# A change to a kernel

A Trainium2 kernel in raw Bass. Each change is traced through the code before it is run; then its result is given, and at the end why.

## The inputs

From the reference program:

~~~python
D_MODEL = 1024
BATCH = 1
SEQ = 1024
DEPTH = 1
CHUNK = 64
D_MIX = D_MODEL
RWKV_HEADS = 8
RWKV_HEAD_DIM = 64
RWKV_WIDTH = RWKV_HEADS * RWKV_HEAD_DIM
DECAY_RANK = 64
A_RANK = 64
GATE_RANK = 128
GN_EPS = 64e-5
ATTN_HEADS = 8
ATTN_HEAD_DIM = 64
ATTN_WIDTH = ATTN_HEADS * ATTN_HEAD_DIM
IDX_HEADS = 8
IDX_DIM = 64
MAX_TOPK = 256
Q_BLOCK = 64
REL_BUCKETS = 32
REL_MAX_DISTANCE = 128
D_FF = 4 * D_MODEL
PLE_DIM = 256
NORM_EPS = 1e-6
LN_EPS = 1e-6
NEG_INF = -1e30
RWKV_SPLITS = (RWKV_WIDTH, DECAY_RANK, RWKV_WIDTH, RWKV_WIDTH, A_RANK, GATE_RANK)
RWKV_COLS = sum(RWKV_SPLITS)
DSA_SPLITS = (ATTN_WIDTH, ATTN_WIDTH, ATTN_WIDTH, IDX_HEADS * IDX_DIM, IDX_DIM, IDX_HEADS)
DSA_COLS = sum(DSA_SPLITS)
IN_COLS = RWKV_COLS + DSA_COLS
kernel_name = 'hybrid_rwkv7_dsa_stream_block'
_drawn_inputs = setup_inputs
def setup_inputs(seed: int = 0) -> dict:
    key = jax.random.key(seed)
    ks = iter(jax.random.split(key, 32))
    nrm = lambda shape, s: jax.random.normal(next(ks), shape, jnp.float32) * s
    gain = lambda shape: 1.0 + nrm(shape, 0.05)
    H, N = RWKV_HEADS, RWKV_HEAD_DIM
    return {
        'x': nrm((BATCH, SEQ, D_MODEL), 1.0),
        'p': nrm((DEPTH, BATCH, SEQ, PLE_DIM), 1.0),
        'w_in': nrm((DEPTH, D_MODEL, IN_COLS), D_MODEL ** -0.5),
        'shift_mu': jax.random.uniform(next(ks), (DEPTH, RWKV_COLS), jnp.float32),
        'rwkv_w0': nrm((DEPTH, RWKV_WIDTH), 1.0) - 1.0,
        'rwkv_w2': nrm((DEPTH, DECAY_RANK, RWKV_WIDTH), 0.5 * DECAY_RANK ** -0.5),
        'rwkv_a0': nrm((DEPTH, RWKV_WIDTH), 0.1),
        'rwkv_a2': nrm((DEPTH, A_RANK, RWKV_WIDTH), 0.5 * A_RANK ** -0.5),
        'rwkv_g2': nrm((DEPTH, GATE_RANK, RWKV_WIDTH), GATE_RANK ** -0.5),
        'rwkv_k_k': 0.85 + nrm((DEPTH, RWKV_WIDTH), 0.05),
        'rwkv_k_a': 1.0 + nrm((DEPTH, RWKV_WIDTH), 0.05),
        'rwkv_r_k': nrm((DEPTH, H, N), 0.1),
        'rwkv_ln_g': gain((DEPTH, RWKV_WIDTH)),
        'rwkv_ln_b': nrm((DEPTH, RWKV_WIDTH), 0.02),
        'idx_k_ln_g': gain((DEPTH, IDX_DIM)),
        'idx_k_ln_b': nrm((DEPTH, IDX_DIM), 0.02),
        'rel_bias': nrm((REL_BUCKETS, ATTN_HEADS), 0.5),
        'w_out': nrm((DEPTH, D_MIX, D_MODEL), D_MIX ** -0.5),
        'w_ffn1': nrm((DEPTH, D_MODEL, D_FF), D_MODEL ** -0.5),
        'w_ffn2': nrm((DEPTH, D_FF, D_MODEL), D_FF ** -0.5),
        'w_ple': nrm((DEPTH, PLE_DIM, D_MODEL), PLE_DIM ** -0.5),
        'w_ple_gate': nrm((DEPTH, D_MODEL, D_MODEL), D_MODEL ** -0.5),
        'norm_mix_pre': gain((DEPTH, D_MODEL)),
        'norm_mix_post': gain((DEPTH, D_MODEL)),
        'norm_ffn_pre': gain((DEPTH, D_MODEL)),
        'norm_ffn_post': gain((DEPTH, D_MODEL)),
        'norm_ple_pre': gain((DEPTH, D_MODEL)),
        'norm_ple_post': gain((DEPTH, D_MODEL)),
    }
def setup_inputs(seed=0):
    import zlib
    import numpy as np
    out = dict(_drawn_inputs(seed))
    spreads = {}
    factors = {'rwkv_k_k': 19.687,
     'rwkv_ln_b': 4.167,
     'idx_k_ln_g': 2.935,
     'idx_k_ln_b': 19.26,
     'norm_ple_pre': 5.697}
    for name, (base, spread) in spreads.items():
        noise = np.random.default_rng([zlib.crc32(name.encode()), seed]).standard_normal(out[name].shape)
        drawn = base * np.exp(spread * noise) if base else spread * noise
        out[name] = __import__('jax').numpy.asarray(drawn.astype(out[name].dtype))
    for name, factor in factors.items():
        out[name] = (out[name] * factor).astype(out[name].dtype)
    return out
~~~

## The kernel

This version passes the check below. Parts that the changes do not touch are left out, as marked.

~~~python
from contextlib import ExitStack
import numpy as np
import concourse.bass as bass
from concourse import mybir
from concourse.alu_op_type import AluOpType as ALU
F32 = mybir.dt.float32
F32R = mybir.dt.float32r
U32 = mybir.dt.uint32
I32 = mybir.dt.int32
ACT = mybir.ActivationFunctionType
AX = mybir.AxisListType
P = 128
SEQ = 1024
D = 1024
KB = D // P
# ... lines 16 to 19 left out
TILES = SEQ // P
CHUNK = 64
HEADS = 8
PAIRS = HEADS // 2
# ... lines 24 to 31 left out
WA_BLK, G_BLK, PAIR_BLK = 0, 1, 2
QI_BLK, KI_BLK, AV_BLK, Q_BLK, AK_BLK = 14, 18, 19, 23, 27
ZBLKS = 31
# ... lines 35 to 45 left out
BWIN = 2 * P
# ... lines 47 to 50 left out
class Scope(ExitStack):
    made = 0
    def __init__(self, nc):
        super().__init__()
        self.nc = nc
        Scope.made += 1
        self.tag = Scope.made
        self.numbers = []
    def sb(self, name, shape, dtype):
        return self.enter_context(self.nc.sbuf_tensor(f"{name}_{self.tag}", shape, dtype))
    def pb(self, name, shape, dtype):
        return self.enter_context(self.nc.psum_tensor(f"{name}_{self.tag}", shape, dtype))
    def sem(self, name):
        if not self.numbers:
            self.callback(self.clear)
        got = self.enter_context(self.nc.semaphore(f"{name}_{self.tag}"))
        self.numbers.append(got.num)
        return got
    def clear(self):
        nums = sorted(self.numbers)
        first = nums[0]
        for a, b in zip(nums, nums[1:] + [None]):
            if b != a + 1:
                self.nc.sync.sem_clear(range(first, a + 1))
                first = b
class Link:
    def __init__(self, eng, sem):
        self.eng, self.sem, self.done, self.base, self.n = eng, sem, 0, 0, 0
# ... lines 79 to 119 left out
def norm_block(nc, src, gain, eps_t, ones, hi=None, lo=None, add_to=None):
    with Scope(nc) as ctx:
# ... lines 122 to 127 left out
        summed = ctx.sem("norm_summed")
        rooted = ctx.sem("norm_rooted")
# ... lines 130 to 136 left out
        def _(act):
            for h in range(NH):
                for k in range(KB):
                    n = h * KB + k
                    if n >= 4:
                        act.wait_ge(summed, n - 3)
                    act.activation(sq[:, n % 4, :], src[:, k, h * HALF:(h + 1) * HALF], ACT.Square).then_inc(squared, 1)
            for h in range(NH):
                act.wait_ge(summed, (h + 1) * KB)
                act.activation(root[:, h, :], sums[:, h, :], ACT.Sqrt, scale=1.0 / D, bias=eps_t[:, 0:1]).then_inc(rooted, 1)
            if hi is not None:
                for n, (h, k) in enumerate(steps):
                    act.wait_ge(scaled, n + 1)
                    act.activation(hi[:, k, h * HALF:(h + 1) * HALF], out[:, n % 4, :], ACT.Copy).then_inc(rounded, 1)
        @block.tensor
        def _(pe):
            for n, (h, k) in enumerate(steps):
                pe.wait_ge(squared, n + 1)
                pe.matmul(sums[:, h, :], ones[:, :], sq[:, n % 4, :], start=(k == 0), stop=(k == KB - 1)).then_inc(summed, 1)
        @block.vector
        def _(dve):
            for h in range(NH):
                dve.wait_ge(rooted, h + 1)
# ... lines 160 to 168 left out
        def _(pool):
            for n, (h, k) in enumerate(steps):
                cut = slice(h * HALF, (h + 1) * HALF)
                if hi is not None:
                    pool.wait_ge(rounded, n + 1)
                    pool.tensor_tensor(lo[:, k, cut], out[:, n % 4, :], hi[:, k, cut].bitcast(F32), ALU.subtract).then_inc(written, 1)
                else:
                    pool.wait_ge(scaled, n + 1)
                    pool.tensor_tensor(add_to[:, k, cut], add_to[:, k, cut], out[:, n % 4, :], ALU.add).then_inc(written, 1)
class Weights:
    def __init__(self, nc, ctx, name):
        self.raw = ctx.sb(f"{name}_raw", [P, 2, KB * P], F32)
        self.hi = [ctx.sb(f"{name}_hi{u}", [P, KB * P], F32R) for u in range(2)]
        self.lo = [ctx.sb(f"{name}_lo{u}", [P, KB * P], F32R) for u in range(2)]
        self.loaded = [ctx.sem(f"{name}_loaded{u}") for u in range(2)]
        self.rounded = ctx.sem(f"{name}_rounded")
        self.split = ctx.sem(f"{name}_split")
        self.multiplied = ctx.sem(f"{name}_multiplied")
    def credit_split(self, pool):
        pool.sem_inc(self.split, 2)
    def credit_multiplied(self, pe):
        pe.sem_inc(self.multiplied, 2)
    def load(self, sp, tile, j, u):
        sp.wait_ge(self.split, j + 1)
        sp.dma_start(self.raw[:, u, :], tile).then_inc(self.loaded[u], 16)
    def round(self, act, j, i, u):
        act.wait_ge(self.loaded[u], i * 16 + 16)
        act.wait_ge(self.multiplied, j + 1)
        act.activation(self.hi[u][:, :], self.raw[:, u, :], ACT.Copy).then_inc(self.rounded, 1)
    def remainder(self, pool, j, u):
        pool.wait_ge(self.rounded, j + 1)
        pool.tensor_tensor(self.lo[u][:, :], self.raw[:, u, :], self.hi[u][:, :].bitcast(F32), ALU.subtract).then_inc(self.split, 1)
def dense(pe, acc, w, u, hi, lo, kblocks, width, m):
    for h in range(NH):
        cut = slice(h * HALF, (h + 1) * HALF)
        for k in range(kblocks):
            col = slice(k * width + m * P, k * width + (m + 1) * P)
            pe.matmul(acc[:, cut], w.hi[u][:, col], hi[:, k, cut], start=(k == 0), stop=False)
            pe.matmul(acc[:, cut], w.hi[u][:, col], lo[:, k, cut], start=False, stop=False)
# ... lines 208 to 220 stand in the diff
            self.w.load(sp, self.io["w_in"][self.first + u], u, u)
    def store(self, sp, j, u, more=True):
        if more:
            self.w.load(sp, self.io["w_in"][j + (self.first + 2)], j + 2, u)
        sp.wait_ge(self.copied, j + 3)
        sp.dma_start(self.zT[j + self.first], self.z[:, u, :]).then_inc(self.stored[u], 16)
    def wait_stored(self, sp, j):
        for u in range(2):
            sp.wait_ge(self.stored[u], 16 * (1 + (j + 2 - u) // 2))
    def multiply(self, pe, j, u):
        pe.wait_ge(self.w.split, j + 3)
        pe.wait_ge(self.copied, j + 1)
        dense(pe, self.acc[:, u, :], self.w, u, *self.h, KB, P, 0).then_inc(self.w.multiplied, 1)
    def credit_copied(self, act):
        act.sem_inc(self.copied, 2)
    def copy(self, act, j, i, u):
        act.wait_ge(self.w.multiplied, j + 3)
        act.wait_ge(self.stored[u], i * 16 + 16)
        act.activation(self.z[:, u, :], self.acc[:, u, :], ACT.Copy).then_inc(self.copied, 1)
# ... lines 240 to 247 left out
def ffn(nc, io, hi, lo, total):
# ... lines 249 to 251 left out
    with Scope(nc) as ctx:
# ... lines 253 to 257 left out
        acc = ctx.pb("ffn_acc", [P, 2, 2, SEQ], F32)
# ... lines 259 to 280 left out
        def _(pe):
            w.credit_multiplied(pe)
            with pe.Fori(0, CHUNKS) as c:
                for n in range(UNITS):
# ... lines 285 to 287 left out
                    if n < CB4:
                        dense(pe, acc[:, u, 0, :], w, u, hi, lo, KB, P, 0).then_inc(w.multiplied, 1)
                    else:
# ... lines 291 to 293 left out
                        dense(pe, acc[:, u, 1, :], w, u, fh, fl, CB4, 2 * P, 1).then_inc(w.multiplied, 1)
        @block.vector
        def _(dve):
            link = Link(dve, own)
            link(dve.memset(total[:, :, :], 0.0))
            dve.sem_inc(read, 2)
            with dve.Fori(0, CHUNKS) as c:
                link.enter(c, 2 * CB4)
                for n in range(UNITS):
                    j, u = c * UNITS + n, n % 2
                    dve.wait_ge(w.multiplied, j + 3)
                    if n < CB4:
                        dve.tensor_scalar(relu[:, :], acc[:, u, 0, :], 0.0, None, ALU.max).then_inc(read, 1)
# ... lines 307 to 309 left out
                        dve.tensor_tensor(fl[:, n, :], sq[:, :], fh[:, n, :].bitcast(F32), ALU.subtract).then_inc(chunk, 1)
                        dve.wait_ge(chunk, c * CB4 + n + 1)
                    else:
                        m = 2 * (n - CB4)
                        dve.tensor_tensor(total[:, m:m + 2, :], total[:, m:m + 2, :], acc[:, u, :, :], ALU.add).then_inc(read, 1)
                        dve.wait_ge(read, j + 3)
                link.leave(2 * CB4, CHUNKS)
def dense_to(nc, src, hi, lo, out):
    with Scope(nc) as ctx:
        w = Weights(nc, ctx, "w_square")
        acc = ctx.pb("square_acc", [P, 2, SEQ], F32)
        copied = ctx.sem("square_copied")
# ... lines 322 to 336 left out
        def _(pe):
            w.credit_multiplied(pe)
            for j, i, u in block_steps(pe, KB):
                pe.wait_ge(w.split, j + 3)
                pe.wait_ge(copied, j + 1)
                dense(pe, acc[:, u, :], w, u, hi, lo, KB, P, 0).then_inc(w.multiplied, 1)
        @block.vector
        def _(dve):
            dve.sem_inc(copied, 2)
            for j, i, u in block_steps(dve, KB):
                dve.wait_ge(w.multiplied, j + 3)
                dve.tensor_copy(out[:, j, :], acc[:, u, :]).then_inc(copied, 1)
def split_rows(nc, src, blocks, hi, lo):
    with Scope(nc) as ctx:
# ... lines 351 to 358 left out
        def _(act):
            act.wait_ge(loaded, 16)
            for k in range(blocks):
                act.activation(hi[:, k, :], raw[:, k, :], ACT.Copy).then_inc(rounded, 1)
# ... lines 363 to 367 left out
def per_layer(nc, io, hi, lo, out):
    PB = PLE // P
    with Scope(nc) as outer:
# ... lines 371 to 376 left out
        with Scope(nc) as ctx:
            w = Weights(nc, ctx, "w_gate")
            gate = ctx.sb("gate", [P, 2, SEQ], F32)
            acc = ctx.pb("gate_acc", [P, 2, 2, SEQ], F32)
# ... lines 381 to 384 left out
            def _(sp):
                for j in range(KB):
                    w.load(sp, io["w_gate"][j], j, j % 2)
            @block.scalar
            def _(act):
                w.round(act, 0, 0, 0)
                for j in range(KB):
                    if j + 1 < KB:
                        w.round(act, j + 1, (j + 1) // 2, (j + 1) % 2)
                    act.wait_ge(w.multiplied, j + 3)
                    if j >= 2:
                        act.wait_ge(read, j - 1)
                    act.activation(gate[:, j % 2, :], acc[:, j % 2, 0, :], ACT.Sigmoid).then_inc(gated, 1)
# ... lines 398 to 403 left out
            def _(pe):
                w.credit_multiplied(pe)
                for j in range(KB):
# ... lines 407 to 411 left out
                    for h in range(NH):
                        cut = slice(h * HALF, (h + 1) * HALF)
                        for k in range(PB):
                            pe.matmul(acc[:, u, 1, cut], wh[:, k, col], ph[:, k, cut], start=(k == 0), stop=False)
                            pe.matmul(acc[:, u, 1, cut], wh[:, k, col], pl[:, k, cut], start=False, stop=False)
                            pe.matmul(acc[:, u, 1, cut], wl[:, k, col], ph[:, k, cut], start=False, stop=(k == PB - 1))
                    dense(pe, acc[:, u, 0, :], w, u, hi, lo, KB, P, 0).then_inc(w.multiplied, 1)
            @block.vector
            def _(dve):
                for j in range(KB):
                    dve.wait_ge(gated, j + 1)
                    dve.tensor_tensor(out[:, j, :], gate[:, j % 2, :], acc[:, j % 2, 1, :], ALU.mult).then_inc(read, 1)
A_T, R_T, B_T, K_T, V_T, BONUS, GATE = range(7)
def project_and_prepare(nc, io, zT, hi, lo, out, rw, ends):
# ... lines 426 to 434 stand in the diff
        rate, a = ctx.sb("decay_rate", [P, SEQ], F32), ctx.sb("a", [P, SEQ], F32)
        csum, before = ctx.sb("rate_sum", [P, SEQ], F32), ctx.sb("rate_sum_before", [P, SEQ], F32)
        e_c = ctx.sb("exp_c", [P, SEQ], F32)
        e_neg, e_before = rate, before
        kk, sq = ctx.sb("kk", [P, SEQ], F32), ctx.sb("kk_squared", [P, SEQ], F32)
        root, inv, mix = sq, sq, diff
        keep = ctx.sb("keep_within_chunk", [P, SEQ], F32)
        same_head = ctx.sb("same_head", [P, P], F32)
        par = ctx.sb("pair_parameters", [P, 8], F32)
        one_less_ka = ctx.sb("one_less_k_a", [P, 1], F32)
        mu_wg = ctx.sb("mu_wg", [P, 2], F32)
# ... lines 446 to 455 stand in the diff
            with eng.Fori(0, PAIRS // 2) as i:
                for e in range(2):
                    first = HEAD + 3 * e
                    yield i * 2 + e, [(i * 6 + first + b, i * 3 + (first + b) // 2, (first + b) % 2) for b in range(4)], i, e
        @block.sync
        def _(sp):
# ... lines 462 to 510 stand in the diff
                act.activation(a[:, :], ps_a[:, :], ACT.Sigmoid, bias=par[:, A0:A0 + 1]).then_inc(gates, 1)
# ... lines 512 to 518 stand in the diff
                act.activation(e_c[:, :], csum[:, :], ACT.Exp, scale=-KAPPA).then_inc(exped, 1)
                act.activation(e_neg[:, :], csum[:, :], ACT.Exp, scale=KAPPA).then_inc(exped, 1)
                act.activation(e_before[:, :], before[:, :], ACT.Exp, scale=-KAPPA).then_inc(exped, 1)
                act.wait_ge(low_rank, p * 3 + 3)
# ... lines 523 to 540 stand in the diff
                    last = pe.matmul(ps[:, cut], lhs, rhs[:, cut], start=True, stop=True)
# ... lines 542 to 549 stand in the diff
                pe.wait_ge(gates, p * 2 + 2)
                both(ps_g, g2[:, :], sg).then_inc(low_rank, 1)
                pe.wait_ge(squares, p + 1)
                both(ps_k, same_head[:, :], sq).then_inc(normed, 1)
                for j, _, u in blocks[1:3]:
                    proj.multiply(pe, j, u)
            for j in range(COUNT - 2, COUNT):
                proj.multiply(pe, j, j % 2)
        @block.gpsimd
        def _(pool):
            v = out[:, V_T, :]
            w.credit_split(pool)
            for j in range(HEAD + 1):
                w.remainder(pool, j, j % 2)
            pool.sem_inc(vmixed, 1)
# ... lines 565 to 571 stand in the diff
                pool.wait_ge(shifted, p * 2 + 1)
                pool.tensor_tensor(v, v, par[:, MU_V:MU_V + 1].broadcast_to([P, SEQ]), ALU.mult).then_inc(shifted, 1)
                pool.wait_ge(shifted, p * 2 + 2)
                pool.tensor_tensor(v, v, zv[:, 1:SEQ + 1], ALU.add).then_inc(vmixed, 1)
                w.remainder(pool, blocks[3][0], blocks[3][2])
            w.remainder(pool, COUNT - 1, (COUNT - 1) % 2)
        @block.vector
        def _(dve):
            link = Link(dve, own)
            for z in (zr, zk, zv):
                link(dve.memset(z[:, 0:1], 0.0))
            link(dve.memset(keep[:, :], 1.0))
            link(dve.memset(keep[:, 0:SEQ:CHUNK], 0.0))
# ... lines 585 to 601 stand in the diff
                dve.tensor_scalar(kk[:, :], k[:, :], par[:, K_K:K_K + 1], None, ALU.mult).then_inc(kk_ready, 1)
                dve.wait_ge(kk_ready, p + 1)
                link(dve.tensor_tensor(diff[:, :], zr[:, 0:SEQ], zr[:, 1:SEQ + 1], ALU.subtract))
                link(dve.scalar_tensor_tensor(r[:, :], diff[:, :], par[:, MU_R:MU_R + 1], zr[:, 1:SEQ + 1], ALU.mult, ALU.add))
                dve.wait_ge(gates, p * 2 + 2)
                dve.tensor_tensor_scan(csum[:, :], keep[:, :], rate[:, :], 0.0, ALU.mult, ALU.add).then_inc(summed, 1)
                dve.wait_ge(summed, p * 2 + 1)
                dve.tensor_tensor(before[:, :], csum[:, :], rate[:, :], ALU.subtract).then_inc(summed, 1)
# ... lines 610 to 616 stand in the diff
                link(dve.tensor_tensor(a[:, :], a[:, :], kk[:, :], ALU.mult))
                dve.wait_ge(exped, p * 3 + 3)
                dve.wait_ge(stored, p * 128 + 128)
                dve.sem_inc(wait_passed, 1)
                dve.scalar_tensor_tensor(out[:, BONUS, :], r[:, :], par[:, R_K:R_K + 1], k[:, :], ALU.mult, ALU.mult)
                dve.scalar_tensor_tensor(out[:, A_T, :], kk[:, :], -1.0, e_before[:, :], ALU.mult, ALU.mult)
                dve.tensor_tensor(out[:, R_T, :], r[:, :], e_c[:, :], ALU.mult)
                dve.tensor_tensor(out[:, B_T, :], a[:, :], e_neg[:, :], ALU.mult)
                dve.tensor_tensor(out[:, K_T, :], k[:, :], e_neg[:, :], ALU.mult).then_inc(done, 1)
                link.leave(PER, PAIRS)
def rwkv_chunks(nc, io, rw, ends, yT, loaded):
    G = 2
    with Scope(nc) as ctx:
        tab = ctx.sb("shape_table", [P, CW], F32)
        ident = tab[:, CI:CI + P]
# ... lines 632 to 643 left out
        ln = ctx.sb("group_norm_gain_bias", [P, PAIRS, 2, P], F32)
# ... lines 645 to 662 left out
        on = per_group("o_normed", [P, P])
        yo = [[ctx.sb(f"y_out{g}{u}", [P, P], F32) for u in range(2)] for g in range(G)]
        bank = [[ctx.pb(f"bank{g}{b}", [P, HALF], F32) for b in range(4)] for g in range(G)]
        names = ("transposed", "laid_out", "v_copied", "products", "products1", "masked", "inverse_start",
                 "level_x", "level_x_copied", "level_sum", "level_added", "g_done", "g_copied", "wu_done",
                 "wu_copied", "ptmt_done", "n_done", "ptmt_copied", "state0_done", "state0", "o_done", "state1_done",
                 "state1", "stats", "rooted", "o_ready", "o_transposed", "unit_done", "chain")
        s = [{n: ctx.sem(f"{n}{g}") for n in names} for g in range(G)]
        stored = [[ctx.sem(f"y_stored{g}{u}") for u in range(2)] for g in range(G)]
# ... lines 672 to 680 left out
        def _(pool):
            for q, i, u, n in units(pool):
                for g in range(G):
                    p = q + g * (PAIRS // G)
                    pool.wait_ge(s[g]["unit_done"], n + 1)
                    pool.dma_start(inp[g][u][:, :, :], rw[p, i * 2 + u]).then_inc(loaded[g][u], 16)
                    for c in range(2):
                        pool.dma_start(dec[g][u][(1 - c) * N:(2 - c) * N, :],
                                       ends[p, i * 4 + (2 * u + c), :].rearrange("(e k) -> k e", e=2),
                                       allow_slow_non_contiguous=True).then_inc(loaded[g][u], 16)
        @block.sync
        def _(sp):
            sp.dma_start(tab[:, :], io["table"]).then_inc(tab_ld, 16)
            sp.dma_start(ln[:, :, :, :], io["ln"].rearrange("q p x c -> p q x c")).then_inc(tab_ld, 16)
            for q, i, u, n in units(sp):
                for g in range(G):
                    sp.wait_ge(s[g]["unit_done"], n + 3)
                    sp.dma_start(yT[q + g * (PAIRS // G), :, bass.ds(i * 2 * P + u * P, P)], yo[g][u][:, :]).then_inc(stored[g][u], 16)
            for g in range(G):
                for u in range(2):
                    sp.wait_ge(stored[g][u], 16 * (PAIRS // G) * (TILES // 2) + 16)
# ... lines 702 to 915 left out
def index_prepare(nc, io, zT, kiT, wi, near):
    with Scope(nc) as ctx:
# ... lines 918 to 931 left out
        loaded, own, biased, bias_out, skewed, nearly, kt_done, kt_copied, rooted, twice_done, ki_done = [
# ... lines 933 to 962 left out
        def _(act):
            act.wait_ge(kt_copied, 2)
            act.activation(sd[:, :], mv[:, :, 1], ACT.Sqrt, bias=ln_eps[:, 0:1]).then_inc(rooted, 1)
        @block.vector
        def _(dve):
# ... lines 968 to 979 left out
            for h in range(HEADS):
                dve.wait_ge(biased, h + 1)
                dve.tensor_scalar(vec[:, h, :], ps_b[:, h % 2, 0:BVEC], ps_b[:, h % 2, 0:1], None, ALU.subtract).then_inc(bias_out, 1)
            dve.wait_ge(rooted, 1)
# ... lines 984 to 990 left out
def values_by_time(nc, io, zT, va):
    with Scope(nc) as ctx:
        ident = ctx.sb("identity", [P, P], F32)
        zv = ctx.sb("z_values", [P, PAIRS, SEQ], F32)
# ... lines 995 to 999 left out
        def _(sp):
            sp.dma_start(ident[:, :], io["table"][:, CI:CI + P]).then_inc(loaded, 16)
            sp.dma_start(zv[:, :, :], zT[AV_BLK:AV_BLK + PAIRS].rearrange("b f s -> f b s")).then_inc(loaded, 16)
# ... lines 1003 to 1010 left out
        def _(act):
            for p in range(0, PAIRS, 2):
                act.wait_ge(v_done, p + 1)
                act.activation(va[:, :, p, :], ps_v[:, p, :].rearrange("s (t f) -> s t f", t=TILES), ACT.Copy).then_inc(v_copied, 1)
        @block.vector
        def _(dve):
            for p in range(1, PAIRS, 2):
                dve.wait_ge(v_done, p + 1)
                dve.tensor_copy(va[:, :, p, :], ps_v[:, p, :].rearrange("s (t f) -> s t f", t=TILES)).then_inc(v_copied, 1)
def index_scores(nc, io, zT, kiT, wi, score, causal):
    tiles = list(range(FIRST, TILES))
    with Scope(nc) as ctx:
# ... lines 1023 to 1026 left out
        cl, multiplied, relued, summed, own = [ctx.sem(n) for n in ("causal_loaded", "multiplied", "relued", "summed", "own")]
        block = ctx.enter_context(nc.Block())
        @block.sync
        def _(sp):
            sp.dma_start(causal[:, :], io["causal"]).then_inc(cl, 16)
            for j, t in enumerate(tiles):
                if j >= 2:
                    sp.wait_ge(multiplied, (j - 1) * HEADS)
                sp.dma_start(qi[:, j % 2, :, :], zT[QI_BLK:QI_BLK + PAIRS, :, t * P:(t + 1) * P].rearrange("b f q -> f b q")).then_inc(loaded[j % 2], 16)
        @block.tensor
        def _(pe):
            for j, t in enumerate(tiles):
                keys = (t + 1) * P
                pe.wait_ge(loaded[j % 2], 16 * (j // 2 + 1))
                for h in range(HEADS):
# ... lines 1042 to 1047 left out
                    last.then_inc(multiplied, 1)
        @block.scalar
        def _(act):
            for j, t in enumerate(tiles):
                keys = (t + 1) * P
                for h in range(HEADS):
                    n = j * HEADS + h
                    act.wait_ge(multiplied, n + 1)
                    if n >= 2:
                        act.wait_ge(summed, n - 1)
                    act.activation(rl[:, n % 2, 0:keys], ps[:, n % 2, 0:keys], ACT.Relu, scale=IDX ** -0.5).then_inc(relued, 1)
        @block.vector
        def _(dve):
            link = Link(dve, own)
            for j, t in enumerate(tiles):
                keys = (t + 1) * P
                for h in range(HEADS):
# ... lines 1065 to 1068 left out
                    else:
                        ins = dve.scalar_tensor_tensor(score[t][:, :], rl[:, n % 2, 0:keys], wi[:, t, h:h + 1], score[t][:, :], ALU.mult, ALU.add)
                    ins.then_inc(summed, 1)
                    dve.wait_ge(summed, n + 1)
                if j == 0:
                    dve.wait_ge(cl, 16)
                link(dve.scalar_tensor_tensor(score[t][:, keys - BWIN:keys], causal[:, :], FMIN, score[t][:, keys - BWIN:keys], ALU.mult, ALU.add))
def project_and_select(nc, io, zT, hi, lo, score, mask, causal):
    tiles = list(range(FIRST, TILES))
# ... lines 1078 to 1084 stand in the diff
        thr = ctx.sb("threshold", [P, T], F32)
        count, need = ctx.sb("count", [P, T], F32), ctx.sb("need", [P, T], F32)
        above, equal, rank, ones = [ctx.sb(n, [P, SEQ], F32) for n in ("above", "equal", "rank", "ones_row")]
        own = ctx.sem("own")
        block = ctx.enter_context(nc.Block())
        @block.sync
        def _(sp):
            proj.start_loads(sp)
            for j, i, u in block_steps(sp, COUNT - 2):
                proj.store(sp, j, u)
            for j in (COUNT - 2, COUNT - 1):
                proj.store(sp, j, j % 2, more=False)
            proj.wait_stored(sp, COUNT - 1)
        @block.scalar
        def _(act):
            proj.credit_copied(act)
            w.round(act, 0, 0, 0)
            for j, i, u in block_steps(act, COUNT - 2):
                w.round(act, j + 1, i + u, 1 - u)
                proj.copy(act, j, i, u)
            w.round(act, COUNT - 1, COUNT // 2 - 1, 1)
            for j in (COUNT - 2, COUNT - 1):
                proj.copy(act, j, j // 2, j % 2)
        @block.gpsimd
        def _(pool):
            w.credit_split(pool)
            for j, i, u in block_steps(pool, COUNT):
                w.remainder(pool, j, u)
        @block.tensor
        def _(pe):
            w.credit_multiplied(pe)
            for j, i, u in block_steps(pe, COUNT):
                proj.multiply(pe, j, u)
# ... lines 1118 to 1151 left out
def attend(nc, io, zT, yT, mask, va, near, loaded):
    with Scope(nc) as ctx:
# ... lines 1154 to 1167 left out
        stored = [ctx.sem(f"y_stored{u}") for u in range(2)]
        (il, scaled, scored, far_set, biased, maxed, negated, exped, turned, turned_copied, weighted, own, o_ready, o_turned,
         done) = [ctx.sem(n) for n in ("ident_loaded", "q_scaled", "scored", "far_set", "biased", "maxed", "negated", "exped", "turned",
# ... lines 1171 to 1179 left out
        def _(sp):
            sp.dma_start(ident[:, :], io["table"][:, CI:CI + P]).then_inc(il, 16)
            for t, i, u, n in pairs(sp):
                sp.wait_ge(done, n + 3)
                sp.dma_start(yT[i * 2 + (PAIRS + u), :, t * P:(t + 1) * P], yo[u][:, :]).then_inc(stored[u], 16)
            for u in range(2):
                sp.wait_ge(stored[u], 16 + 16 * TILES * PAIRS // 2)
        @block.gpsimd
        def _(pool):
            for t, i, u, n in pairs(pool):
                keys = (t + 1) * P
                w = min(keys, BWIN)
                pool.wait_ge(done, n + 1)
                pool.dma_start(kT[u][:, 0:keys], zT[i * 2 + (AK_BLK + u), :, 0:keys]).then_inc(loaded[u], 16)
                pool.dma_start(qT[u][:, :], zT[i * 2 + (Q_BLK + u), :, t * P:(t + 1) * P]).then_inc(loaded[u], 16)
                for e in range(2):
                    pool.wait_ge(maxed, n * 2 + (e + 1))
                    pool.tensor_tensor(mh[e][:, keys - w:keys], mask[t][:, keys - w:keys], near[:, i * 4 + (2 * u + e), BWIN - w:BWIN], ALU.add).then_inc(biased, 1)
        @block.tensor
        def _(pe):
            pe.wait_ge(il, 16)
            for t, i, u, n in pairs(pe):
# ... lines 1202 to 1210 left out
                for e in range(2):
# ... lines 1212 to 1217 left out
                    if e == 0:
                        pe.wait_ge(done, n + 2)
# ... lines 1220 to 1226 left out
        def _(act):
            for t, i, u, n in pairs(act):
                keys = (t + 1) * P
                act.wait_ge(loaded[u], i * 32 + (t * (PAIRS // 2) + 1) * 32)
# ... lines 1231 to 1275 left out
def store_x(nc, x, out):
    with Scope(nc) as ctx:
        stored = ctx.sem("x_stored")
# ... lines 1279 to 1283 left out
def build(nc, io, zT, yT, parts="zradwfp"):
    with Scope(nc) as ctx:
# ... lines 1286 to 1301 left out
        if "z" in parts:
            rw = nc.dram_tensor("rwkv_factors", (PAIRS, TILES, P, 7, P), F32, kind="Internal").ap()
            ends = nc.dram_tensor("chunk_decays", (PAIRS, SEQ // CHUNK, P), F32, kind="Internal").ap()
            with Scope(nc) as c2:
                held = c2.sb("factors_then_masks", [P, 7 * SEQ], F32)
                near = held[:, 0:HEADS * BWIN].rearrange("p (h c) -> p h c", h=HEADS)
                first = [HEADS * BWIN + t * (t + 1) // 2 * P for t in range(TILES + 1)]
                mask = [held[:, first[t]:first[t + 1]] for t in range(TILES)]
                with Scope(nc) as c3:
                    hi = c3.sb("h_hi", [P, KB, SEQ], F32R)
                    lo = c3.sb("h_lo", [P, KB, SEQ], F32R)
# ... lines 1313 to 1328 left out
        with Scope(nc) as c2:
            x = c2.sb("x", [P, KB, SEQ], F32)
            hi = c2.sb("h_hi", [P, KB, SEQ], F32R)
            lo = c2.sb("h_lo", [P, KB, SEQ], F32R)
# ... lines 1333 to 1347 left out
def lay_out(inputs):
    a = {k: np.asarray(v) for k, v in inputs.items()}
    w_in = a["w_in"][0]
# ... lines 1351 to 1354 left out
    w_in = np.concatenate([w_in[:, cols], pad, w_in[:, np.concatenate([av, q, ak])]], 1)
# ... lines 1356 to 1370 left out
        "w_in": tiles(w_in, KB),
# ... lines 1372 to 1388 left out
def kernel(**inputs):
# ... lines 1390 to 1393 left out
    io = {n: nc.dram_tensor(n, v.shape, mybir.dt.from_np(v.dtype), kind="ExternalInput").ap() for n, v in arrays.items()}
    io["out"] = nc.dram_tensor("out", (P, KB, SEQ), F32, kind="ExternalOutput").ap()
    zT = nc.dram_tensor("zT", (ZBLKS, P, SEQ), F32, kind="Internal").ap()
# ... lines 1397 to 1401 left out
~~~

## The check

Each version is built for the chip and then run in the instruction-level simulator with its race detector on. The run must end, and the outputs must be finite and agree with the reference within bounds. A version can fail by a data race, a semaphore race, a deadlock, NaN or inf, wrong values, a read of memory that it has not written, or a refusal by the build. The simulator fills memory that was never written with NaN and refuses most reads of bytes that still belong to an earlier tile.

## Change 1, to the kernel above

~~~diff
--- before.py
+++ after.py
@@ -208,13 +208,13 @@
             last = pe.matmul(acc[:, cut], w.lo[u][:, col], hi[:, k, cut], start=False, stop=(k == kblocks - 1))
     return last
 class Projection:
-    def __init__(self, nc, ctx, io, zT, hi, lo, first, count):
+    def __init__(self, nc, ctx, io, zT, hi, lo, first, own_place=True):
         self.w = Weights(nc, ctx, "w_in")
-        self.io, self.zT, self.h, self.first, self.count = io, zT, (hi, lo), first, count
-        self.z = ctx.sb("z_out", [P, 2, SEQ], F32)
+        self.io, self.zT, self.h, self.first = io, zT, (hi, lo), first
+        self.z = ctx.sb("z_out", [P, 2, SEQ], F32) if own_place else None
         self.acc = ctx.pb("z_acc", [P, 2, SEQ], F32)
         self.copied = ctx.sem("z_copied")
-        self.stored = [ctx.sem(f"z_stored{u}") for u in range(2)]
+        self.stored = [ctx.sem(f"z_block_stored{u}") for u in range(2)]
     def start_loads(self, sp):
         for u in range(2):
             sp.sem_inc(self.stored[u], 16)
@@ -426,9 +426,10 @@
     HEAD = PAIR_BLK + 3
     COUNT = KI_BLK + 1
     with Scope(nc) as ctx:
-        proj = Projection(nc, ctx, io, zT, hi, lo, 0, COUNT)
+        zr, zk, zv = z = [ctx.sb(n, [P, SEQ + 1], F32) for n in ("z_r", "z_k", "z_v")]
+        place = lambda j: (2, 1)[j] if j < PAIR_BLK else (j - PAIR_BLK) % 3
+        proj = Projection(nc, ctx, io, zT, hi, lo, 0, own_place=False)
         w = proj.w
-        zr, zk, zv = [ctx.sb(n, [P, SEQ + 1], F32) for n in ("z_r", "z_k", "z_v")]
         diff = ctx.sb("shift_diff", [P, SEQ], F32)
         wa, sg = ctx.sb("tanh_zw_and_za", [P, SEQ], F32), ctx.sb("sigmoid_zg", [P, SEQ], F32)
         r, k = ctx.sb("r", [P, SEQ], F32), ctx.sb("k", [P, SEQ], F32)
@@ -446,10 +447,11 @@
         w2a2, g2 = ctx.sb("w2a2_pair", [P, P], F32), ctx.sb("g2_pair", [P, P], F32)
         ps_w, ps_a = [ctx.pb(n, [P, SEQ], F32) for n in ("ps_w_and_g", "ps_a_and_norm")]
         ps_g, ps_k = ps_w, ps_a
-        ldw, ldz, ldp, mixed_wg, acted_wg = [ctx.sem(n) for n in ("ld_wg", "ld_z", "ld_par", "mixed_wg", "acted_wg")]
+        ldw, ldp, mixed_wg, acted_wg = [ctx.sem(n) for n in ("ld_wg", "ld_par", "mixed_wg", "acted_wg")]
         own, low_rank, gates, summed, exped, squares, normed, rooted, shifted, done, stored, vmixed, copied = [
             ctx.sem(n) for n in ("own", "low_rank", "gates", "rates_summed", "exped", "squares", "norms_summed",
                                  "rooted", "v_shifted", "factors_done", "stored", "v_mixed", "gate_copied")]
+        zstored = [ctx.sem(f"z_stored{b}") for b in range(3)]
         kk_ready, wait_passed = ctx.sem("kk_ready"), ctx.sem("wait_passed")
         block = ctx.enter_context(nc.Block())
         def steps(eng):
@@ -462,49 +464,44 @@
             proj.start_loads(sp)
             for dst, src in ((mu_wg, io["mu_wg"]), (same_head, io["table"][:, CB:CB + P])):
                 sp.dma_start(dst[:, :], src).then_inc(ldw, 16)
-            for j in range(HEAD):
-                proj.store(sp, j, j % 2)
-                if j == G_BLK + 1:
-                    proj.wait_stored(sp, G_BLK)
-                    sp.dma_start(zr[:, 1:SEQ + 1], zT[WA_BLK]).then_inc(ldw, 16)
-                    sp.dma_start(zk[:, 1:SEQ + 1], zT[G_BLK]).then_inc(ldw, 16)
-            sp.wait_ge(mixed_wg, 2)
+            for j in range(2, HEAD + 2):
+                proj.w.load(sp, io["w_in"][j], j, j % 2)
             for p, blocks, i, e in steps(sp):
                 sp.wait_ge(done, p + 1)
-                sp.wait_ge(vmixed, p + 1)
-                for u in range(2):
-                    sp.wait_ge(proj.stored[u], i * 48 + 16 * (1 + (HEAD + 3 * e + 1 - u) // 2))
-                sp.dma_start(zk[:, 1:SEQ + 1], zT[p * 3 + (PAIR_BLK + 1)]).then_inc(ldz, 16)
-                sp.dma_start(zr[:, 1:SEQ + 1], zT[p * 3 + PAIR_BLK]).then_inc(ldz, 16)
-                sp.dma_start(zv[:, 1:SEQ + 1], zT[p * 3 + (PAIR_BLK + 2)]).then_inc(ldz, 16)
                 sp.dma_start(par[:, :], io["pair"][p]).then_inc(ldp, 16)
                 sp.dma_start(w2a2[:, :], io["w2a2"][p]).then_inc(ldp, 16)
                 sp.dma_start(g2[:, :], io["g2"][p]).then_inc(ldp, 16)
-                for j, _, u in blocks[:3]:
-                    proj.store(sp, j, u)
-                sp.wait_ge(done, p + 2)
-                sp.wait_ge(vmixed, p + 2)
-                sp.wait_ge(copied, p + 2)
-                for q in range(7):
-                    sp.dma_start(rw[p, :, :, q, :].rearrange("i f t -> f i t"), out[:, q, :].rearrange("f (i t) -> f i t", i=TILES)).then_inc(stored, 16)
-                sp.dma_start(ends[p].rearrange("c f -> f c"), e_c[:, CHUNK - 1:SEQ:CHUNK], allow_slow_non_contiguous=True).then_inc(stored, 16)
+                for b, (j, _, u) in enumerate(blocks[:3]):
+                    proj.w.load(sp, io["w_in"][j + 2], j + 2, u)
+                    sp.wait_ge(proj.copied, j + 3)
+                    sp.dma_start(zT[j], z[b][:, 1:SEQ + 1]).then_inc(zstored[b], 16)
             for j in range(COUNT - 2, COUNT):
-                proj.store(sp, j, j % 2, more=False)
-            proj.wait_stored(sp, COUNT - 1)
+                sp.wait_ge(proj.copied, j + 3)
+                sp.dma_start(zT[j], z[place(j)][:, 1:SEQ + 1]).then_inc(zstored[place(j)], 16)
+            for b in range(3):
+                sp.wait_ge(zstored[b], 16 + 16 * PAIRS + (16 if b < 2 else 0))
             sp.wait_ge(stored, 128 + PAIRS * 128)
         @block.scalar
         def _(act):
+            def copy(j, b, u):
+                act.wait_ge(w.multiplied, j + 3)
+                act.activation(z[b][:, 1:SEQ + 1], proj.acc[:, u, :], ACT.Copy).then_inc(proj.copied, 1)
             proj.credit_copied(act)
             w.round(act, 0, 0, 0)
             for j in range(HEAD):
                 w.round(act, j + 1, (j + 1) // 2, (j + 1) % 2)
-                proj.copy(act, j, j // 2, j % 2)
-                if j == HEAD - 2:
+                if j == PAIR_BLK + 1:
+                    act.wait_ge(mixed_wg, 2)
+                copy(j, place(j), j % 2)
+                if j == PAIR_BLK + 1:
                     act.wait_ge(mixed_wg, 2)
                     act.activation(wa[0:N, :], out[0:N, 0, :], ACT.Tanh).then_inc(acted_wg, 1)
                     act.activation(wa[N:P, :], out[N:P, 0, :], ACT.Copy).then_inc(acted_wg, 1)
                     act.activation(sg[:, :], out[:, 1, :], ACT.Sigmoid).then_inc(acted_wg, 1)
             for p, blocks, _, _ in steps(act):
+                def copy_next(b):
+                    act.wait_ge(zstored[b], p * 16 + 16)
+                    copy(blocks[b][0], b, blocks[b][2])
                 w.round(act, *blocks[1])
                 act.wait_ge(low_rank, p * 3 + 2)
                 act.activation(rate[:, :], ps_w[:, :], ACT.Sigmoid, bias=par[:, W0:W0 + 1]).then_inc(gates, 1)
@@ -512,7 +509,8 @@
                 act.wait_ge(kk_ready, p + 1)
                 act.activation(sq[:, :], kk[:, :], ACT.Square).then_inc(squares, 1)
                 w.round(act, *blocks[2])
-                proj.copy(act, *blocks[0])
+                act.wait_ge(summed, p * 2 + 1)
+                copy_next(0)
                 act.wait_ge(normed, p + 1)
                 act.activation(root[:, :], ps_k[:, :], ACT.Sqrt).then_inc(rooted, 1)
                 act.wait_ge(summed, p * 2 + 2)
@@ -523,18 +521,25 @@
                 act.wait_ge(stored, p * 128 + 128)
                 act.activation(out[:, GATE, :], ps_g[:, :], ACT.Copy).then_inc(copied, 1)
                 w.round(act, *blocks[3])
-                proj.copy(act, *blocks[1])
-                proj.copy(act, *blocks[2])
+                copy_next(1)
+                act.wait_ge(done, p + 2)
+                act.wait_ge(vmixed, p + 2)
+                act.wait_ge(copied, p + 2)
+                for q in range(7):
+                    act.dma_start(rw[p, :, :, q, :].rearrange("i f t -> f i t"), out[:, q, :].rearrange("f (i t) -> f i t", i=TILES)).then_inc(stored, 16)
+                act.dma_start(ends[p].rearrange("c f -> f c"), e_c[:, CHUNK - 1:SEQ:CHUNK], allow_slow_non_contiguous=True).then_inc(stored, 16)
+                copy_next(2)
             w.round(act, COUNT - 1, (COUNT - 1) // 2, (COUNT - 1) % 2)
             for j in range(COUNT - 2, COUNT):
-                proj.copy(act, j, j // 2, j % 2)
+                act.wait_ge(zstored[place(j)], PAIRS * 16 + 16)
+                copy(j, place(j), j % 2)
         @block.tensor
         def _(pe):
             w.credit_multiplied(pe)
             for j in range(HEAD):
                 proj.multiply(pe, j, j % 2)
             pe.wait_ge(acted_wg, 3)
-            pe.wait_ge(ldw, 64)
+            pe.wait_ge(ldw, 32)
             def both(ps, lhs, rhs):
                 for h in range(NH):
                     cut = slice(h * HALF, (h + 1) * HALF)
@@ -542,8 +547,8 @@
                 return last
             for p, blocks, _, _ in steps(pe):
                 pe.wait_ge(ldp, p * 48 + 48)
-                pe.wait_ge(done, p + 1)
                 pe.wait_ge(copied, p + 1)
+                pe.wait_ge(rooted, p + 1)
                 both(ps_w, w2a2[0:N, :], wa[0:N, :]).then_inc(low_rank, 1)
                 both(ps_a, w2a2[N:P, :], wa[N:P, :]).then_inc(low_rank, 1)
                 proj.multiply(pe, blocks[0][0], blocks[0][2])
@@ -565,7 +570,7 @@
             for p, blocks, _, _ in steps(pool):
                 w.remainder(pool, blocks[1][0], blocks[1][2])
                 w.remainder(pool, blocks[2][0], blocks[2][2])
-                pool.wait_ge(ldz, p * 48 + 48)
+                pool.wait_ge(proj.copied, p * 3 + (HEAD + 2))
                 pool.wait_ge(ldp, p * 48 + 48)
                 pool.wait_ge(stored, p * 128 + 128)
                 pool.tensor_tensor(v, zv[:, 0:SEQ], zv[:, 1:SEQ + 1], ALU.subtract).then_inc(shifted, 1)
@@ -585,17 +590,20 @@
             dve.sem_inc(done, 1)
             dve.sem_inc(stored, 128)
             dve.sem_inc(copied, 1)
-            dve.wait_ge(ldw, 64)
-            link(dve.tensor_tensor(diff[:, :], zr[:, 0:SEQ], zr[:, 1:SEQ + 1], ALU.subtract))
-            dve.scalar_tensor_tensor(out[:, 0, :], diff[:, :], mu_wg[:, 0:1], zr[:, 1:SEQ + 1], ALU.mult, ALU.add).then_inc(mixed_wg, 1)
-            dve.wait_ge(mixed_wg, 1)
-            link(dve.tensor_tensor(diff[:, :], zk[:, 0:SEQ], zk[:, 1:SEQ + 1], ALU.subtract))
-            dve.scalar_tensor_tensor(out[:, 1, :], diff[:, :], mu_wg[:, 1:2], zk[:, 1:SEQ + 1], ALU.mult, ALU.add).then_inc(mixed_wg, 1)
+            dve.sem_inc(rooted, 1)
+            for b in range(3):
+                dve.sem_inc(zstored[b], 16)
+            dve.wait_ge(ldw, 32)
+            for j, x in ((WA_BLK, zv), (G_BLK, zk)):
+                dve.wait_ge(proj.copied, j + 3)
+                link(dve.tensor_tensor(diff[:, :], x[:, 0:SEQ], x[:, 1:SEQ + 1], ALU.subtract))
+                dve.scalar_tensor_tensor(out[:, j, :], diff[:, :], mu_wg[:, j:j + 1], x[:, 1:SEQ + 1], ALU.mult, ALU.add).then_inc(mixed_wg, 1)
+                dve.wait_ge(mixed_wg, j + 1)
             dve.wait_ge(acted_wg, 3)
             with dve.Fori(0, PAIRS) as p:
                 PER = 11
                 link.enter(p, PER)
-                dve.wait_ge(ldz, p * 48 + 48)
+                dve.wait_ge(proj.copied, p * 3 + (HEAD + 1))
                 dve.wait_ge(ldp, p * 48 + 48)
                 link(dve.tensor_tensor(diff[:, :], zk[:, 0:SEQ], zk[:, 1:SEQ + 1], ALU.subtract))
                 link(dve.scalar_tensor_tensor(k[:, :], diff[:, :], par[:, MU_K:MU_K + 1], zk[:, 1:SEQ + 1], ALU.mult, ALU.add))
@@ -610,7 +618,7 @@
                 link(dve.tensor_scalar(one_less_ka[:, :], par[:, K_A:K_A + 1], -1.0, 1.0, ALU.mult, ALU.add))
                 link(dve.tensor_scalar(mix[:, :], a[:, :], par[:, K_A:K_A + 1], one_less_ka[:, 0:1], ALU.mult, ALU.add))
                 link(dve.tensor_tensor(k[:, :], k[:, :], mix[:, :], ALU.mult))
-                dve.wait_ge(rooted, p + 1)
+                dve.wait_ge(rooted, p + 2)
                 link(dve.tensor_scalar(root[:, :], root[:, :], 1e-12, None, ALU.max))
                 link(dve.reciprocal(inv[:, :], root[:, :]))
                 link(dve.tensor_tensor(kk[:, :], kk[:, :], inv[:, :], ALU.mult))
@@ -1078,7 +1086,7 @@
     T = len(tiles)
     COUNT = ZBLKS - AV_BLK
     with Scope(nc) as ctx:
-        proj = Projection(nc, ctx, io, zT, hi, lo, AV_BLK, COUNT)
+        proj = Projection(nc, ctx, io, zT, hi, lo, AV_BLK)
         w = proj.w
         junk = {t: ctx.sb(f"compared{t}", [P, (t + 1) * P], mybir.dt.bfloat16) for t in tiles}
         bit, cur, cand, low31, sel = [ctx.sb(n, [P, T], U32) for n in ("bit", "prefix", "candidate", "low31", "bit_kept")]
~~~

### Trace

1. Hunks in order.
   - `Projection` drops `count`, makes `z` optional, and renames its store semaphores `z_block_stored`.
   - `project_and_prepare` creates `z = [zr, zk, zv]` and `place`, with no `z_out`.
   - `ldz` goes and `zstored[0..2]` arrives.
   - SP loses the zT reloads, the `vmixed` wait and the rw/ends stores. It stores `z[b]` to zT.
   - ACT copies PSUM straight into `z[b][:, 1:SEQ+1]` and issues the seven rw DMAs and the `ends` DMA.
   - PE waits `ldw` 32, and `rooted` in place of `done`.
   - Pool waits `proj.copied`.
   - DVE adds credits for `rooted` and `zstored`, mixes WA from zv and G from zk, and waits `proj.copied` and `rooted, p + 2`.
   - `project_and_select` calls the new constructor.

2. Names and shapes. `zr, zk, zv = z = [...]` binds both targets. DVE's `for z in (zr, zk, zv)` makes a local name in its own function only. The destination `z[b][:, 1:SEQ+1]` is 1024 wide, as is `acc[:, u, :]`. Space falls by 8 KiB per partition. `place` gives 0→2, 1→1, 2→0, 3→1, 4→2, 17→0, 18→1. In the second user `own_place` defaults to True, so `store` and `copy` still have `z`.

3. Prologue. Can block 3 overwrite G in zk, or block 4 overwrite WA in zv? ACT waits `mixed_wg` 2 before copy 3. DVE posts it after reading both, behind `copied` 3 and 4. That needs only copies 0 and 1, issued earlier. PE multiply 4 needs `copied` 5, that is copies 0..2, also before the wait. `acted_wg` then reaches 3. `ldw` is two DMAs, 32. Column 0 is set by linked memsets and the copies never touch it.

4. Consumer counts, with HEAD = 5 and a credit of 2. DVE waits `p*3+6`: 6 at p=0 (blocks 0..3), 9 at p=1 (through 6), 15 at p=3 (through 12). Pool waits `p*3+7`: 7, 10, 16, through blocks 4, 7, 13. Each is exactly the r and k blocks, or v, of that pair. Only ACT raises `proj.copied`.

5. Overwriting z[b] in pair p.
   - zr: `act.wait_ge(summed, p * 2 + 1)` follows DVE's linked computation of r.
   - zk: read for k at the start of DVE's pair, thus also before `summed`.
   - zv: pool's last read posts `vmixed`, and ACT waits `vmixed, p + 2` before `copy_next(2)`.
   - The store of the previous content is covered by `zstored[b] >= p*16+16`: 16 at p=0 from the credit, 64 at p=3 from the credit plus three stores.
   - The tail waits 80 for z[0] and z[1], and SP ends on 96, 96, 80.

   All four counts agree.

6. Progress of pair 0. SP issues par, then load 7 (split 8, remainder 5), then waits `copied` 8. ACT: round 6, `low_rank` 2, round 7 (multiplied 8, block 5), `summed` 1, copy 5. SP goes on to load 8 and ACT to round 8, which needs PE's block 6. PE's block 6 needs `copied` 7 and split 9, both reached. Copy 6 follows. Then ACT waits `done` 2, `vmixed` 2, `copied` 2. DVE needs `rooted` 2 and `exped` 3, already issued by ACT, and pool needs `copied` 7. Copy 7 follows the DMAs. At p=3 the loads are 16, 17, 18, and 18 is rounded after the loop. No cycle appears.

7. Does SP's par reload lose protection with `vmixed` gone? SP passed `copied` for blocks[2] of the previous pair, and that copy lies behind ACT's waits on `vmixed` and `done`. The same chain covers w2a2 and g2, since ACT waited `low_rank, p*3+3`.

8. PE without `done`. ps_w was last read by the GATE copy (`copied, p + 1`) and ps_a by the square root (`rooted, p + 1`). At p=0 the DVE credit alone meets `rooted` 1, because ACT's first increment needs PE's `normed` later. The `rate` and `a` buffers, rewritten by ACT next pair, were read by DVE before `done`, which ACT now waits on itself. That hazard is covered by ACT's program order.

9. The moved DMAs. Writers of `out` in pair p+1: DVE waits `stored, p * 128 + 128`, pool does too, and ACT does before GATE. All seven planes are covered. The increments come after `done` and `vmixed` of their pair, so earlier waits cannot be met by them.

10. The eighth DMA reads `e_c[:, CHUNK - 1:SEQ:CHUNK]`. Which wait protects `e_c` from `act.activation(e_c[:, :], csum[:, :], ACT.Exp, ...)` of the next pair? In pair 1 ACT passes, in order: round 9, `low_rank` 5, `kk_ready` 2, round 10, `summed` 3, `zstored[0]` 32, `normed` 2, `summed` 4. Then it writes e_c. `act.wait_ge(stored, p * 128 + 128)`, 256 here, stands after the three exponentials.

11. Could another engine carry the completion? DVE reaches its `stored` wait only after `exped, p * 3 + 3`, later than the write. Pool waits `stored` 256 in pair 1, but its results are `shifted`, `vmixed` and remainder of blocks[3], none needed before this e_c write. PE's `copied` 2 was posted behind `stored` 128 only. `zstored` and `ldp` come from SP's DMAs. `wait_passed` has no waiter in the printed function. So no semaphore path exists from the end of pair 0's `ends` read to pair 1's write.

12. What ordered it earlier? SP issued `ends` and then z and par loads of the next pair on one queue, and their completion reached ACT through `ldp`, PE and `low_rank`. The Trainium skill's DMA page says that, within one queue of one SDMA engine, a later descriptor's completion means the earlier one has finished reading. That is weak, since engines are independent, but it was a path for a source read. With `ends` on ACT's queue and par on SP's, even that path is gone. ACT issuing both the DMA and the exponential gives issue order only, as DMA data movement is asynchronous and completion is the semaphore.

13. Remaining places. zT blocks 0..4 are no longer stored, yet later users read from QI_BLK = 14 upward, and 14..18 are stored. The final `stored` wait is 640, the credit plus four pairs. Blocks 0..4 need no reload.

14. Weighing. Counts, buffers and progress hold. The one open access is ACT's write of e_c in pairs 1 to 3 against the preceding `ends` DMA read. The time gap in a real run is long, so values would probably stay right, and a detector that looks at overlap alone might stay silent. One that works from ordering would report it. The forecast is a data race on e_c.

Verdict before the run: it fails with a data race (chance of passing: 42 in 100).

### Result

The version failed with a data race.

~~~text
RaceCondition: Single-core race (core 0)
WRITE(exp_c_8) without proper synchronization with prior op READ(exp_c_8) that updates stored_8 to 256, but this WRITE only waited on stored_8 >= 128. The prior op is SDMA packets on HWDGE queue of Activation (qActDynamicHW) engines 0,1,2,3,4,5,6,7,8,9,10,11,12,13,14,15 (#7 on engine 0).
Prior Instruction I-580 : ACT DMACopy out=[dt.float32@chunk_decays_set:R[Activation_tmp_578][[1, 128], [128, 16], [1, 1]], R64[Activation_bcreg1_lo:Activation_bcreg1_hi]] in=[dt.float32@exp_c_8_set+63:[[1024, 128], [64, 16], [1, 1]], R64[Activation_bcreg1_lo:Activation_bcreg1_hi]] queue=qActDynamicHW mode=Copy oob_is_err=True cce_op=AluOpType.bypass single_packet=False ant_dge_precooked=True  update:S[stored_8]+=16
Current Instruction I-626 : ACT Activation wait:S[rates_summed_8]>=R[Activation_tmp_623] out=[dt.float32@exp_c_8_set:[[1024, 128], [1, 1024]]] in=[dt.float32@rate_sum_8_set:[[1024, 128], [1, 1024]], 0, -0.6065306597126334, 0] func=ActivationFunctionType.Exp  update:S[exped_8]++1
~~~

## Trying a fix

Step 10 found it: I-580 is pair 0's `ends` read, taking `stored_8` to 256, and I-626 is pair 1's `e_c` write, covered only to 128. ACT's existing `stored` wait must precede that write; there it still guards GATE.

~~~diff
--- before.py
+++ after.py
@@ -515,9 +515,9 @@
                 act.activation(root[:, :], ps_k[:, :], ACT.Sqrt).then_inc(rooted, 1)
                 act.wait_ge(summed, p * 2 + 2)
+                act.wait_ge(stored, p * 128 + 128)
                 act.activation(e_c[:, :], csum[:, :], ACT.Exp, scale=-KAPPA).then_inc(exped, 1)
                 act.activation(e_neg[:, :], csum[:, :], ACT.Exp, scale=KAPPA).then_inc(exped, 1)
                 act.activation(e_before[:, :], before[:, :], ACT.Exp, scale=-KAPPA).then_inc(exped, 1)
                 act.wait_ge(low_rank, p * 3 + 3)
-                act.wait_ge(stored, p * 128 + 128)
                 act.activation(out[:, GATE, :], ps_g[:, :], ACT.Copy).then_inc(copied, 1)
                 w.round(act, *blocks[3])
~~~

In pair 1 the wait asks for 256, the credit plus all eight DMAs of pair 0, so the `ends` read is finished before `e_c` changes. Those DMAs were issued earlier by ACT, and pair 0 needs only DVE's credit, so no cycle arises. GATE still follows the wait in ACT's order, and no count or space changes. What remains is a second fault hidden behind the first, in the `zstored`, `rooted` or `proj.copied` waits; their counts recount correctly. Chance of passing: 88 in 100.

The patched version passed the check.

The pass, on the simulator and not on a chip, confirms the missing order and its cure by moving one line. The check covered the other hunks too and reported no second fault there. The wait takes more than `e_c` needs: the count of `stored` covers all eight DMAs, so the three exponentials now also wait for the previous pair's seven `rw` stores, and that overlap is given up. No further place shows the same slip.

## Why change 1 failed

The deciding rule is on the Trainium skill's DMA page: the full completion increment shows that a DMA is done, its issue does not, so issue order on ACT does not hold back its own later write. A chip has no ordering here either, so `ends` could receive the next pair's values; not run.

Before the change SP issued `ends` and then the next pair's par loads, whose completion reached ACT through `ldp`, PE and `low_rank`. Moving `ends` to ACT's queue cut that path.

The trace in hindsight. The forecast was right, for the right cause. Step 10 decided it, and step 11 closed the side paths.

Step 12 is false in "That is weak, since engines are independent": the message shows `ends` on engines 0 to 15, and a par load over 128 partitions also uses 16. Within one queue of one engine a later packet's write comes after an earlier packet's read, so each engine had finished its `ends` reads before its par write.

The result settles step 14's doubt whether the detector would stay silent about a long time gap: it reports missing order. Step 8's swap of `done` for `rooted`, and the counts and waits of steps 3 to 6, stand unchanged in the patched version.

To carry over. When a DMA that reads a buffer moves to SP's or ACT's queue and the buffer's next writer is a compute instruction, as here, list every wait that this writer passes before the write and find one that needs, directly or through other engines, that DMA's full completion. The full completion of a later DMA on the same queue also serves, if that DMA writes on every DMA engine that the read used. A wait placed after the write, or order that held only on the old queue, does not count.
